# A change to a kernel

A Trainium2 kernel in raw Bass. Each change is traced through the code before it is run; then its result is given, and at the end why.

## The inputs

From the reference program:

~~~python
D_MODEL = 1024
BATCH = 1
SEQ = 512
DEPTH = 2
DEC_BATCH = 8
DEC_SEQ = 1
PAST_LEN = 4096
PAGE_SIZE = 128
N_ATT_LAYERS = (DEPTH + 1) // 2
N_CONV_LAYERS = DEPTH // 2
ATT_WIDTH = D_MODEL // 2
N_ATT_HEADS = 4
ATT_HD = ATT_WIDTH // (2 * N_ATT_HEADS)
Q_BLOCK = 128
N_BUCKETS = 32
MAX_DISTANCE = 128
RG_WIDTH = D_MODEL // 2
RG_BLOCKS = 8
RG_BD = RG_WIDTH // RG_BLOCKS
RG_CONV = 4
RG_C = 8.0
SC_WIDTH = D_MODEL
SC_CONV = 3
N_KEYS = 128
N_EXPERTS = N_KEYS * N_KEYS
PEER_HEADS = 8
PEER_KDIM = 256
PEER_TOPK = 16
PEER_BLOCK = 256
EPS = 1e-6
SPLIT_A = (ATT_WIDTH, 2 * ATT_WIDTH, 3 * ATT_WIDTH, 3 * ATT_WIDTH + RG_WIDTH)
IN_A_WIDTH = 3 * ATT_WIDTH + 2 * RG_WIDTH
kernel_name = "hybrid_diffattn_rglru_shortconv_peer_step"
~~~

The reference program's inputs, by name, type and shape:

~~~text
x_prompt: float32 [1, 512, 1024]
x_sample: float32 [8, 1, 1024]
cache_k: float32 [1, 320, 128, 4, 128]
cache_v: float32 [1, 320, 128, 4, 128]
page_table: int32 [8, 32]
state_rglru_h: float32 [1, 8, 512]
state_rglru_conv: float32 [1, 8, 3, 512]
state_sconv: float32 [1, 8, 2, 1024]
rel_bias: float32 [32, 4]
norm_mix: float32 [2, 1024]
norm_ffn: float32 [2, 1024]
norm_final: float32 [1024]
w_in_a: float32 [1, 1024, 2560]
w_out_a: float32 [1, 1024, 1024]
lambda_q1: float32 [1, 64]
lambda_k1: float32 [1, 64]
lambda_q2: float32 [1, 64]
lambda_k2: float32 [1, 64]
subln_g: float32 [1, 128]
rg_conv_w: float32 [1, 4, 512]
rg_conv_b: float32 [1, 512]
rg_wa: float32 [1, 8, 64, 64]
rg_ba: float32 [1, 512]
rg_wi: float32 [1, 8, 64, 64]
rg_bi: float32 [1, 512]
rg_lambda: float32 [1, 512]
w_in_c: float32 [1, 1024, 3072]
sc_conv_w: float32 [1, 3, 1024]
w_out_c: float32 [1, 1024, 1024]
peer_wq: float32 [2, 1024, 2048]
peer_keys: float32 [2, 8, 2, 128, 128]
peer_u: float32 [2, 16384, 1024]
peer_v: float32 [2, 16384, 1024]
~~~

## The kernel

This version passes the check below. Parts that the changes do not touch are left out, as marked.

~~~python
import math
from contextlib import ExitStack
import concourse.bass as bass
import numpy as np
from concourse import mybir
# ... lines 6 to 11 stand in the diff
P = 128
D = 1024
KD = D // P
SEQ = 512
TILES = SEQ // P
DEC = 8
TOK = SEQ + DEC
# ... lines 19 to 28 left out
BUCKETS = 32
PH = 8
TOPK = 16
NKEY = 128
NEXP = NKEY * NKEY
HC = 2 * PH
SEL = PH * TOPK
# ... lines 36 to 45 left out
SUB = GP // P
PSLOTS = 4
GSLOTS = 8
GBODY = 2 * GSLOTS
LAST = SEL // GBODY
GRP = 4
DT = 2
GT = TILES - DT
NCH = NEXP // P
RANGES = 4
CH = NCH // RANGES
CB = 4
OT = DT * P // CH
# ... lines 59 to 64 stand in the diff
    exact = BUCKETS // 2
    n = np.maximum(dist, 0)
    nf = np.maximum(n, 1).astype(np.float32)
    far = exact + (np.log(nf / np.float32(exact)) / np.float32(math.log(128 / exact))
                   * np.float32(BUCKETS - exact)).astype(np.int32)
    return np.where(n < exact, n, np.minimum(far, BUCKETS - 1))
def shape_constants():
    j = np.arange(SEQ + P - 1)
    oh = np.zeros((BUCKETS + 1, SEQ + P - 1), np.float32)
    dist = SEQ - 1 - j
    ok = dist >= 0
    oh[bucket(dist)[ok], j[ok]] = 1.0
    oh[BUCKETS, ~ok] = 1.0
    b = bucket(PAST - np.arange(PAST))
    assert (b[:-GP] == BUCKETS - 1).all()
    ohd = np.zeros((BUCKETS, SUB + 1, P), np.float32)
    ohd[BUCKETS - 1, SUB, :] = 1.0
    for i in range(SUB):
        ohd[b[-GP + i::SUB], i, np.arange(P)] = 1.0
    ident = np.eye(P, dtype=np.float32)
    sel = np.zeros((DEC, DEC, P), np.float32)
    for i in range(DEC):
        sel[i, i] = 1.0
    part = np.arange(P)
    rep = (part[None, :] % DEC == np.arange(DEC)[:, None]).astype(np.float32)
    small = np.zeros((P, 16 + 16 + DEC + P + 1), np.float32)
    small[:, 40 + P] = part % (P // PG)
# ... lines 92 to 98 stand in the diff
    def __call__(self, ins):
        self.n += 1
        ins.then_inc(self.sem, 1)
        self.eng.wait_ge(self.sem, self.n)
    def clear(self):
        self.eng.sem_clear(self.sem)
        self.n = 0
# ... lines 106 to 116 left out
def attention_order():
    order = []
    for turn in range(DEC + 1):
        for tick in range(NG):
# ... lines 121 to 123 left out
            if turn < DEC and tick in (0, 2, 4, 6):
                order.append(({0: "maximum", 2: "spread", 4: "subtract", 6: "sum"}[tick], turn))
# ... lines 126 to 146 left out
def program(nc, ins, outs, ctx):
    def sb(name, shape, dt=F32):
        return ctx.enter_context(nc.sbuf_tensor(name, shape, dt))
    def sem(name):
        return ctx.enter_context(nc.semaphore(name))
    xs = sb("xs", [P, TILES + 1, D])
    hn = sb("hn", [P, TILES + 1, D])
    hT = sb("hT", [P, KD, TOK])
    gain = sb("gain", [P, D])
    ident = sb("ident", [P, P])
    ones = sb("ones", [P, P])
    rep = sb("rep", [DEC, P])
    small = sb("small", [P, 16 + 16 + DEC + P + 1])
    io128 = small[:, 40:40 + P]
    prm = sb("prm", [P, NPRM])
# ... lines 162 to 168 stand in the diff
        assert off + n <= AREA, (off, shape)
        v = area[:, off:off + n]
        if len(shape) == 2:
            v = v.rearrange("p (a b) -> p a b", a=shape[0])
        elif len(shape) == 3:
            v = v.rearrange("p (a b c) -> p a b c", a=shape[0], b=shape[1])
        return v
    cat = hT
    wr = area[:, 26400:26400 + 2 * KD * BLK].rearrange("p (s k c) -> p s k c", s=2, k=KD)
    lamv = at(24000, 4, HD)
    selb = area[0:DEC, 34600:34600 + DEC * P].rearrange("p (b c) -> p b c", b=DEC)
# ... lines 180 to 189 left out
    pgi = area[:, 35640:35640 + DEC * NG].bitcast(I32)
    pgf = at(35640 + DEC * NG, DEC * NG)
    qb = hn[:, 0:TILES, :].rearrange("p t c -> p (t c)").rearrange("p (b c) -> p b c", b=DEC)
    obs = hn[0:8, 0:TILES, :].rearrange("p t c -> p (t c)").rearrange("p (b c) -> p b c", b=DEC)
# ... lines 194 to 200 left out
    ohs = area[0:BUCKETS + 1, 33700:33700 + SEQ + P - 1]
    rbx = area[0:BUCKETS + 1, 34340:34340 + HEADS]
    rbw = area[0:BUCKETS + 1, 34350:34350 + P]
    bd = hn[:, TILES, 0:(SUB + 1) * 8].rearrange("p (a b) -> p a b", a=SUB + 1)
    ohd = area[0:BUCKETS, 35900:35900 + (SUB + 1) * P].rearrange("p (a b) -> p a b", a=SUB + 1)
    rbs = hn[0:BUCKETS, TILES, 400:404]
    rb0 = hn[0:DEC, TILES, 408:412]
    snew = hn[0:DEC, TILES, 512:1024]
    sn8 = hn[0:DEC, TILES, 416:424]
    sdg = hn[0:DEC, TILES, 432:496]
# ... lines 211 to 221 left out
    cxd = at(8272, KD, DEC, SCC)
    bgT = at(8464, KD, TOK)
    cvT = at(12624, KD, TOK)
    wqs = [at(j * KD * BLK, KD, BLK) for j in range(4)]
    keys = at(16384, HC, NKEY)
    pq = at(18432, 2, HC, P)
    sc = at(22528, HC, NKEY)
# ... lines 229 to 261 stand in the diff
    e2oh = [at(22528 + i * OT * P, OT, P) for i in range(2)]
# ... lines 263 to 269 stand in the diff
    dve_steps, act_steps, pool_steps = sem("dve_steps"), sem("act_steps"), sem("pool_steps")
    consts = sem("consts")
    x_landed = sem("x_landed")
    gain_landed = sem("gain_landed")
    gain_used = sem("gain_used")
    weights_landed = [sem("weights_landed0"), sem("weights_landed1")]
    weights_used = sem("weights_used")
# ... lines 277 to 337 left out
    A_Q = 2 * (TILES + 1) + TILES + 1 + DEC
    A_QB = 2 * (TILES + 1) + 3 * (TILES + 1) + 2 * 2 * RB + 2 * TILES + DEC + 1
    A_PEER = 2 * (TILES + 1) + PH + 1 + HC // 4 * (2 * TILES - 1) + DT + 2
    A_CG = A_QB + 2 * HEADS + 2 * HEADS * TILES + 4 * RB + A_PEER + 2 * (TILES + 1) + 2 * KD
    A_BG = A_CG + 2 * KD
    GROUPS = GT * 2 * SEL // GRP + 2 * PH // GRP
    n_stores = [0]
# ... lines 345 to 351 stand in the diff
        sp.dma_start(h0s[:, :, :], ins["h0"]).then_inc(state_landed, 16)
        sp.dma_start(xd[:, :, :, 0:RGC - 1], ins["rgbuf"]).then_inc(state_landed, 16)
        x3 = ins["x_prompt"].rearrange("(t p) d -> p t d", p=P)
        sp.dma_start(xs[:, 0:TILES, :], x3).then_inc(x_landed, 16)
        sp.dma_start(xs[0:DEC, TILES, :], ins["x_sample"]).then_inc(x_landed, 16)
        for i in range(PG):
            sp.dma_start(pgi[i * (P // PG):(i + 1) * (P // PG), :],
                         ins["page_table"][i:i + 1, :].broadcast_to([P // PG, DEC * NG])).then_inc(page_table_landed, 16)
        nblk = [0]
        def weight(k=1):
            for _ in range(k):
# ... lines 363 to 400 left out
        assert nblk[0] == len(W_ORDER)
        y3 = outs["y_prompt"].rearrange("(t p) d -> p t d", p=P)
        for t in range(TILES + 1):
            sp.wait_ge(normed, 4 * (TILES + 1) + t + 1)
            dst = y3[:, t, :] if t < TILES else outs["y_sample"]
            sp.dma_start(dst, hn[0:rows(t), t, :]).then_inc(stored, 16)
# ... lines 407 to 410 left out
    def _(pool):
# ... lines 412 to 426 left out
        def group(l, what, idx, half):
            for i in range(GRP):
                r = half * GRP + i
                pool.indirect_dma_start(ring[r], None, ins[what + str(l)],
                                        bass.IndirectOffsetOnAxis(ap=idx[:, i:i + 1], axis=0)).then_inc(rows_landed[half], 16)
        def gathers(l, what, tile_ix, g0):
            with pool.Fori(0, LAST) as i:
                pool.sem_clear(pool_steps)
                for n in range(GBODY // GRP):
                    if n % 2 == 0:
                        o = n // 2 * GSLOTS
                        pool.tensor_copy(ixs[:, o:o + GSLOTS], tile_ix[:, bass.ds(i * GBODY + o, GSLOTS)])\
                            .then_inc(pool_steps, 1)
                    wait_apart(pool, go, row_groups_free, i * (GBODY // GRP) + (g0 + n + 1))
                    pool.wait_ge(pool_steps, n // 2 + 1)
                    group(l, what, ixs[:, n * GRP:(n + 1) * GRP], n % 2)
        for l in range(2):
            base = l * GROUPS
            pool.wait_ge(mixer_steps, 5 + l)
            pool.memset(pqd, 0.0).then_inc(zeros_ready, 1)
            pool.wait_ge(chosen, l * (TILES + 2) + 2)
            for n, what in enumerate(("peer_u", "peer_v")):
                for half in range(2):
                    pool.wait_ge(row_groups_free, base + 2 * n + half + 1)
                    group(l, what, dix[:, half * GRP:(half + 1) * GRP], half)
            for t in reversed(range(GT)):
                pool.wait_ge(chosen, l * (TILES + 2) + (3 if t == GT - 1 else 6))
                g0 = base + DG + (GT - 1 - t) * 2 * SEL // GRP
                gathers(l, "peer_u", eix[:, t, :], g0)
                gathers(l, "peer_v", eix[:, t, :], g0 + SEL // GRP)
    @block.tensor
    def _(pe):
        na, nv, nb = [0], [0], [0]
        turns = [4, 0]
        def abank():
            g = na[0]
            na[0] += 1
# ... lines 464 to 476 left out
        def wblock():
            n = nb[0]
            nb[0] += 1
            pe.wait_ge(weights_landed[n % 2], 16 * (n // 2 + 1))
            return wr[:, n % 2, :, :]
        def transposes(norm):
            for t in range(TILES + 1):
                r = rows(t)
                pe.wait_ge(normed, norm * (TILES + 1) + t + 1)
                for k0 in range(0, KD, 4):
                    b = abank()
                    for k in range(4):
                        m = pe.transpose(b[:, k * P:k * P + r], hn[0:r, t, (k0 + k) * P:(k0 + k + 1) * P],
                                         ident[0:r, 0:r])
                    m.then_inc(act_bank_full, 1)
        def natural(bank_of, ready, lhs):
# ... lines 493 to 498 left out
            pe.wait_ge(ready, (na if bank_of is abank else nv)[0])
            pe.sem_inc(weights_used, 1)
        def tlayout(bank_of, ready, counter):
            w = wblock()
            for c in range(BLK // P):
                for half in range(2):
                    b = bank_of()
                    for k in range(KD):
                        m = pe.matmul(b[:, 0:HALF], w[:, k, c * P:(c + 1) * P], hT[:, k, half * HALF:(half + 1) * HALF],
                                      start=(k == 0), stop=(k == KD - 1))
# ... lines 509 to 515 stand in the diff
        pe.sem_inc(gates_in_psum, 2)
        transposes(0)
        pe.wait_ge(act_bank_free, na[0])
        natural(abank, act_bank_full, hT)
        pe.wait_ge(act_bank_free, na[0])
        for b_ in range(DEC):
            b = abank()
            pe.matmul(b[:, :], selb[:, b_, :], z[0:DEC, TILES, 0:AW], start=True, stop=True).then_inc(act_bank_full, 1)
        for _ in range(2):
            natural(abank, act_bank_full, hT)
        for _ in range(2):
            tlayout(abank, act_bank_full, na)
        pe.wait_ge(act_bank_free, na[0])
        for t in range(TILES):
            for part in range(2):
                b = abank()
                for h in range(HEADS):
                    m = pe.transpose(b[:, h * P:(h + 1) * P], z[:, t, part * AW + h * P:part * AW + (h + 1) * P],
                                     ident[:, :])
# ... lines 535 to 537 left out
        for i in range(SUB + 1):
            m = pe.matmul(b[:, i * HEADS:(i + 1) * HEADS], ohd[:, i, :], rbs, start=True, stop=True)
# ... lines 540 to 548 left out
        def maximum(b_):
            pe.wait_ge(dec_maxima, 2 * b_ + 1)
            b = vbank()
            pe.transpose(b[0:8, 0:P], kq[:, 8 * b_:8 * b_ + 8], ident[:, :]).then_inc(dve_bank_full, 1)
# ... lines 553 to 580 left out
        def outputs(n):
# ... lines 582 to 584 left out
            for kb in range(i + 1):
                m = pe.transpose(b[:, kb * P:(kb + 1) * P], wt[:, n % 2, kb * P:(kb + 1) * P], ident[:, :])
            m.then_inc(act_bank_full, 1)
            pe.wait_ge(act_bank_free, na[0])
# ... lines 589 to 605 left out
        for b_ in range(DEC):
            for h in range(HEADS):
                m = pe.matmul(o[:, b_ * 8 + 2 * h:b_ * 8 + 2 * h + 2], obs[:, b_, h * P:(h + 1) * P],
                              ident[0:8, 2 * h:2 * h + 2], start=True, stop=True, skip_group_check=True)
# ... lines 610 to 615 left out
        for c in range(RB):
            pe.wait_ge(conved, c + 1)
            for m_ in range(2):
                for half in range(2):
# ... lines 620 to 623 left out
        for _ in range(2):
            natural(vbank, dve_bank_full, cat)
        def peer(l, norm):
            transposes(norm)
            pe.wait_ge(act_bank_free, na[0])
# ... lines 629 to 693 left out
            pe.wait_ge(act_bank_full, na[0])
# ... lines 695 to 731 left out
            pe.wait_ge(act_bank_free, na[0])
# ... lines 733 to 753 left out
        pe.wait_ge(act_bank_free, na[0])
        for _ in range(2):
            tlayout(abank, act_bank_full, na)
        for _ in range(2):
            tlayout(vbank, dve_bank_full, nv)
        for _ in range(2):
            tlayout(abank, act_bank_full, na)
        pe.wait_ge(mixer_steps, 6)
        for _ in range(2):
# ... lines 763 to 765 left out
    def _(act):
        na = [0]
        step = Chain(act, act_steps)
# ... lines 769 to 785 left out
        act.dma_start(gain[:, :], ins["gain0"].broadcast_to([P, D])).then_inc(gain_landed, 16)
# ... lines 787 to 793 left out
        act.wait_ge(act_bank_full, na[0])
# ... lines 795 to 815 left out
        act.wait_ge(act_bank_free, na[0])
        act.dma_start(ohd, ins["c_ohd"]).then_inc(scalar_dmas, 16)
        act.dma_start(rbs, ins["rel_bias"]).then_inc(scalar_dmas, 16)
        act.dma_start(rb0, ins["rel_bias"][0:1, :].broadcast_to([DEC, HEADS])).then_inc(scalar_dmas, 16)
        act.dma_start(ohs, ins["c_oh"]).then_inc(scalar_dmas, 16)
# ... lines 821 to 828 left out
        for t in range(TILES):
            for part in range(2):
                b = take()
                dst = (qT if part == 0 else kT)[:, :, cols(t)]
                src = b[:, :].rearrange("p (h c) -> p h c", h=HEADS)
                act.mul(dst, src, HD ** -0.5 if part == 0 else 1.0).then_inc(act_bank_free, 1)
# ... lines 835 to 842 left out
        act.wait_ge(act_bank_free, na[0])
        act.wait_ge(scalar_dmas, 16 * 6)
        for h in range(HEADS):
            if h:
                act.wait_ge(act_bank_full, na[0])
            act.copy(rbw, rbx[:, h:h + 1].broadcast_to([BUCKETS + 1, P])).then_inc(act_results, 1)
# ... lines 849 to 855 left out
            act.wait_ge(act_bank_free, na[0])
            act.sem_inc(wide_ready, 1)
        def subtract(b_):
# ... lines 859 to 889 left out
        for c in range(RB):
            for m_, dst in enumerate((gr_, gi_)):
                for half in range(2):
                    b = take()
                    o = PRM["ba" if m_ == 0 else "bi"] + c
                    act.activation(dst[:, c, half * HALF:(half + 1) * HALF], b[:, 0:HALF], ACT.Sigmoid,
                                   bias=prm[:, o:o + 1]).then_inc(act_bank_free, 1)
        act.wait_ge(act_bank_free, na[0])
# ... lines 898 to 908 left out
        def peer(l, norm):
# ... lines 910 to 916 left out
            def last_queries():
                act.wait_ge(zeros_ready, l + 1)
                for h in range(PH):
                    b = take()[:, 0:2 * (P + DEC)].rearrange("p (a c) -> p a c", a=2)
                    step(act.copy(pq[:, 0, 2 * h:2 * h + 2, :], b[:, :, 0:P]))
                    act.copy(pqd[:, :, h, h * DEC:(h + 1) * DEC], b[:, :, P:P + DEC]).then_inc(act_bank_free, 1)
            def scores(turns):
# ... lines 924 to 928 left out
                act.wait_ge(act_bank_free, na[0])
                act.sem_inc(scores_ready, 1)
            def exps(turns, r, nh):
                act.wait_ge(top_scores_ready, l * (TILES + 1) + turns + 1)
                act.activation(s16[0:r, 0:nh, :], s16[0:r, 0:nh, :], ACT.Exp).then_inc(top_exps_ready, 1)
# ... lines 934 to 944 left out
            step(act.copy(scd, b[0:DP, 0:2 * P].rearrange("p (c n) -> p c n", c=2)))
# ... lines 946 to 948 left out
            exps(0, DP, 1)
# ... lines 950 to 953 left out
            act.wait_ge(act_bank_free, na[0])
            act.sem_inc(dec_rows_spread, 1)
            exps(1, P, PH)
            queries(0)
            scores(1)
            act.wait_ge(dots_ready, l * (GT + 1) + 1)
            act.activation(ddot[:, :], ddot[:, :], ACT.Gelu_apprx_tanh).then_inc(act_results, 1)
            queries(1)
            scores(2)
            exps(2, P, PH)
# ... lines 964 to 967 left out
            exps(3, P, PH)
# ... lines 969 to 971 left out
            exps(4, P, PH)
            def gelu(n, c):
                wait_apart(act, go, first_done, n + 5)
                wait_apart(act, go, coefs_ready, n + 1)
                act.activation(ga[:, c % 2, :], ps[c % 2][:, 0:DT * P], ACT.Gelu_apprx_tanh).then_inc(gelu_done, 1)
            for r in range(RANGES):
# ... lines 978 to 983 left out
                if r % 2 == 0:
                    act.wait_ge(dots_ready, l * (GT + 1) + r // 2 + 2)
                    act.activation(dots[:, :], dots[:, :], ACT.Gelu_apprx_tanh).then_inc(act_results, 1)
        def next_gain(n):
            act.wait_ge(gain_used, n)
            act.dma_start(gain[:, :], ins[f"gain{n}"].broadcast_to([P, D])).then_inc(gain_landed, 16)
# ... lines 990 to 993 left out
        act.wait_ge(act_bank_free, na[0])
        act.dma_start(cxd[:, :, :, 0:SCC - 1], ins["sbuf0"]).then_inc(scalar_dmas, 16)
        for dst in (cgT, bgT):
            for j in range(2):
                for c in range(BLK // P):
                    for half in range(2):
                        b = take()
                        act.copy(dst[:, j * 4 + c, half * HALF:(half + 1) * HALF], b[:, 0:HALF]).then_inc(act_bank_free, 1)
# ... lines 1002 to 1011 left out
    def _(dve):
        step = Chain(dve, dve_steps)
# ... lines 1014 to 1021 left out
        def squares(t):
            r = rows(t)
            step(dve.tensor_tensor_reduce(hn[0:r, t, :], xs[0:r, t, :], xs[0:r, t, :], 1.0 / D, EPS,
                                          ALU.mult, ALU.add, st[0:r, 40 + t:41 + t]))
        def norm(left):
# ... lines 1027 to 1034 left out
            for t in range(TILES + 1):
                r = rows(t)
                dve.scalar_tensor_tensor(hn[0:r, t, :], xs[0:r, t, :], st[0:r, 40 + t:41 + t], gain[0:r, :], ALU.mult, ALU.mult)\
# ... lines 1038 to 1040 left out
        def add_out():
            for j in range(2):
                for t in range(TILES + 1):
                    r = rows(t)
                    b = take()
                    x = xs[0:r, t, j * BLK:(j + 1) * BLK]
                    dve.tensor_tensor(x, x, b[0:r, :], ALU.add).then_inc(dve_bank_free, 1)
                    if j == 1:
# ... lines 1049 to 1055 stand in the diff
        lam_ = prm[:, PRM["lam"]:PRM["lam"] + RB]
        step(dve.scalar_tensor_tensor(st[:, 24:28], lam_, -1.0, lam_, ALU.mult, ALU.min))
        dve.sem_inc(lambda_ready, 1)
        dve.sem_inc(key_slots_free, PSLOTS)
        dve.sem_inc(value_slots_free, len(vpages) - 1)
        dve.sem_inc(row_groups_free, 2)
        dve.sem_inc(coefs_ready, 2)
# ... lines 1063 to 1065 left out
        step(dve.tensor_scalar(pgf, pgf, float(P // SUB), small[:, 40 + P:41 + P], ALU.mult, ALU.add))
# ... lines 1067 to 1074 left out
        step(dve.tensor_scalar(t_, y_, 2.0, None, ALU.add))
# ... lines 1076 to 1079 left out
        for k in range(17, 0, -2):
            step(dve.tensor_tensor(t_, t_, q2, ALU.mult))
            step(dve.tensor_scalar(t_, t_, 1.0 / k, None, ALU.add))
        step(dve.tensor_tensor(t_, t_, y_, ALU.mult))
        step(dve.tensor_scalar(y_, prm[:, PRM["lam"]:PRM["lam"] + 4], -1.0, 0.0, ALU.mult, ALU.max))
        step(dve.scalar_tensor_tensor(sp_, t_, 2.0, y_, ALU.mult, ALU.add))
# ... lines 1086 to 1088 left out
        def key_sums(n):
            b_, g = divmod(n, NG)
            dve.wait_ge(dve_steps, product[n])
            dve.tensor_reduce(s[:, b_, g * SUB:(g + 1) * SUB, :].rearrange("p j c -> p (j c)"),
                              pages[n % PSLOTS].rearrange("p g c -> p (g c)").rearrange("p (a d) -> p a d", d=HD),
                              AX.X, ALU.add).then_inc(key_slots_free, 1)
        def keys_(n):
            kp = pages[n % PSLOTS]
            dve.wait_ge(keys_landed[n % PSLOTS], 16 * (n // PSLOTS + 1))
            dve.tensor_tensor(kp, kp, qb[:, n // NG:n // NG + 1, :].broadcast_to([P, SUB, AW]), ALU.mult)\
                .then_inc(dve_steps, 1)
# ... lines 1100 to 1108 left out
        step(dve.tensor_reduce(sn8, snew.rearrange("p (a d) -> p a d", d=HD), AX.X, ALU.add))
        step(dve.scalar_tensor_tensor(sn8.rearrange("p (h c) -> p h c", c=2), sn8.rearrange("p (h c) -> p h c", c=2),
                                      HD ** -0.5, rb0.unsqueeze(2).broadcast_to([DEC, HEADS, 2]), ALU.mult, ALU.add))
        step(dve.memset(s[:, :, PAGES, :], MASK))
        eye = ident[0:DEC, 0:DEC].unsqueeze(2).broadcast_to([DEC, DEC, 8])
        sd = sdg.rearrange("p (b c) -> p b c", b=DEC)
        step(dve.tensor_scalar(sd, eye, -MASK, MASK, ALU.mult, ALU.add))
        step(dve.tensor_tensor(s[0:DEC, :, PAGES, :], sn8.unsqueeze(1).broadcast_to([DEC, DEC, 8]), eye, ALU.mult))
        step(dve.tensor_tensor(s[0:DEC, :, PAGES, :], s[0:DEC, :, PAGES, :], sd, ALU.add))
        dve.wait_ge(act_bank_free, A_QB)
        dve.wait_ge(lambda_exps_ready, 1)
        step(dve.tensor_tensor(st[:, 10:11], st[:, 8:9], st[:, 9:10], ALU.subtract))
        step(dve.tensor_scalar(st[:, 11:12], st[:, 10:11], LAM0, -1.0, ALU.add, ALU.mult))
        step(dve.tensor_scalar(st[:, 12:13], prm[:, PRM["subln"]:PRM["subln"] + 1], 1.0 - LAM0, None, ALU.mult))
        turns[:] = [3, nv[0]]
        dve.sem_inc(value_slots_free, 1)
        def maximum(b_):
# ... lines 1126 to 1129 left out
            dve.tensor_tensor(last, last, bd[:, 0:SUB, :], ALU.add).then_inc(dve_steps, 1)
            dve.tensor_tensor(far, far, bd[:, SUB, :].unsqueeze(1).broadcast_to([P, PAGES - SUB, 8]), ALU.add)\
                .then_inc(dve_steps, 1)
            step.n += 2
            dve.wait_ge(dve_steps, step.n)
            dve.tensor_reduce(kq[:, 8 * b_:8 * b_ + 8], s[:, b_, :, :].rearrange("p j c -> p c j"), AX.X, ALU.max)\
                .then_inc(dec_maxima, 1)
        def spread(b_):
            b = take()
            step(dve.tensor_reduce(st[0:8, 2:3], b[0:8, 0:P], AX.X, ALU.max))
            dve.sem_inc(dve_bank_free, 1)
            dve.tensor_scalar(kq[0:8, 64 + 8 * b_:64 + 8 * b_ + 8], ident[0:8, 0:8], st[0:8, 2:3], None, ALU.mult)\
                .then_inc(dec_maxima, 1)
        def subtract(b_):
            b = take()
            v = s[:, b_, :, :]
            step(dve.tensor_tensor(v, v, b[:, 0:8].unsqueeze(1).broadcast_to([P, PAGES + 1, 8]), ALU.subtract))
            dve.sem_inc(dve_bank_free, 1)
            dve.sem_inc(dec_logits_ready, 1)
        def sum_(b_):
            dve.wait_ge(dec_exps_ready, b_ + 1)
            step(dve.tensor_reduce(kq[:, 8 * b_:8 * b_ + 8], s[:, b_, :, :].rearrange("p j c -> p c j"), AX.X, ALU.add))
        def logits(n):
# ... lines 1153 to 1156 left out
            for c in range(2):
                b = take()
                dve.tensor_tensor(lg[:, n % 2, c, 0:w], b[:, 0:w], bias[:, h, (TILES - 1 - i) * P:SEQ], ALU.add)\
                    .then_inc(dve_bank_free, 1)
            for c in range(2):
                dve.wait_ge(dve_bank_free, nv[0] - 1 + c)
                dve.tensor_reduce(st[:, m + c:m + c + 1], lg[:, n % 2, c, 0:w], AX.X, ALU.max, negate=True)\
                    .then_inc(block_logits_ready, 1)
        def weights(n):
# ... lines 1166 to 1171 left out
            dve.scalar_tensor_tensor(wt[:, n % 2, 0:w], lg[:, n % 2, 1, 0:w], st[:, m + 5:m + 6], l0, ALU.mult, ALU.add)\
                .then_inc(block_weights_ready, 1)
            dve.wait_ge(block_weights_ready, n + 1)
        def headnorm(h):
            b = take()
            step(dve.tensor_scalar(rs, b[:, :], 1.0 / P, EPS, ALU.mult, ALU.add))
# ... lines 1178 to 1182 left out
        mine = dict(keys=keys_, maximum=maximum, spread=spread, subtract=subtract, sum=sum_, logits=logits,
# ... lines 1184 to 1197 left out
        step(dve.tensor_tensor(kq[:, 0:32], kq[:, 0:32], kq[:, 128:160], ALU.add))
        dve.tensor_tensor(kq[:, 32:64], kq[:, 0:32], kq[:, 0:32], ALU.mult).then_inc(mixer_steps, 1)
        b = take()
        step(dve.tensor_scalar(kq[:, 64:96], b[:, 0:32], 1.0 / P, EPS, ALU.mult, ALU.add))
# ... lines 1202 to 1208 left out
        step(dve.memset(kq[0:DP, 0:DP], 0.0))
        step(dve.tensor_copy(kq[0:DP, DP:P], ident[0:DP, 0:DP]))
        dve.wait_ge(outputs_stored, 16 * 4)
        dve.wait_ge(state_landed, 32)
        for c in range(RB):
            for dst, src in ((xc[:, c, 0:SEQ], lambda i: xp[:, c, i:i + SEQ]), (xc[:, c, SEQ:TOK], lambda i: xd[:, c, :, i])):
                o = PRM["conv_w"] + c * RGC
                bb = PRM["conv_b"] + c
                step(dve.tensor_scalar(dst, src(0), prm[:, o:o + 1], prm[:, bb:bb + 1], ALU.mult, ALU.add))
                for i in range(1, RGC):
                    step(dve.scalar_tensor_tensor(dst, src(i), prm[:, o + i:o + i + 1], dst, ALU.mult, ALU.add))
# ... lines 1220 to 1223 left out
        step(dve.tensor_scalar(ua, u, 1.0, None, ALU.add))
        step(dve.reciprocal(ua, ua))
        step(dve.tensor_scalar(ub, u, -1.0, 1.0, ALU.mult, ALU.add))
# ... lines 1227 to 1232 left out
        for c in range(RB):
            step(dve.tensor_tensor_scan(hs[:, c, 0:SEQ], ub[:, c, 0:SEQ], u[:, c, 0:SEQ], 0.0, ALU.mult, ALU.add))
        dve.wait_ge(state_landed, 32)
        step(dve.tensor_tensor(hs[:, :, SEQ:TOK], ub[:, :, SEQ:TOK], h0s[:, :, :], ALU.mult))
        step(dve.tensor_tensor(hs[:, :, SEQ:TOK], hs[:, :, SEQ:TOK], u[:, :, SEQ:TOK], ALU.add))
# ... lines 1238 to 1242 left out
        def choose(r, nh, sc, wait_places, beside=()):
            beside = list(beside)
            every = (5 * 3 * nh) // (len(beside) + 1)
            count = [0]
            def top16(n, row, best, where):
# ... lines 1248 to 1253 left out
                for stage in stages:
                    for i in range(n):
                        if done[i]:
                            dve.wait_ge(dve_steps, done[i])
                        stage(i).then_inc(dve_steps, 1)
                        step.n += 1
                        done[i] = step.n
                        count[0] += 1
                        if beside and count[0] % every == 0:
                            beside.pop(0)()
                dve.wait_ge(dve_steps, step.n)
            top16(2 * nh, lambda i: sc[0:r, i, :], lambda i: v16[0:r, i, :], lambda i: i16[0:r, i, :])
# ... lines 1266 to 1278 stand in the diff
                work()
            n = nh * TOPK
            chosen_s = s16[0:r, 0:nh, :]
            step(dve.tensor_copy(gsum[0:r, 0:nh], s16[0:r, 0:nh, 0]))
# ... lines 1283 to 1305 stand in the diff
            step(dve.tensor_reduce(g, v, AX.X, ALU.add))
            step(dve.reciprocal(g, g))
            step(dve.tensor_tensor(dst, v, g.unsqueeze(2).broadcast_to([r, nh, TOPK]), ALU.mult))
        def onehots(n, c, e2, e1, r, tok):
            wait_apart(dve, go, gates_in_psum, n + 1)
            iota = io128[:, r * CH:(r + 1) * CH].unsqueeze(1).broadcast_to([P, OT, CH])
            dve.tensor_tensor(e2[c % 2], io128[:, :].unsqueeze(1).broadcast_to([P, OT, P]),
                              eT[:, 1, bass.ds(tok, OT)].unsqueeze(2).broadcast_to([P, OT, P]), ALU.is_equal)\
                .then_inc(dve_steps, 1)
            dve.tensor_tensor(e1[c % 2], iota, eT[:, 0, bass.ds(tok, OT)].unsqueeze(2).broadcast_to([P, OT, CH]),
                              ALU.is_equal).then_inc(dve_steps, 1)
            step.n += 2
            dve.wait_ge(dve_steps, step.n)
            dve.tensor_tensor(e1[c % 2], e1[c % 2],
                              eT[:, 2, bass.ds(tok, OT)].unsqueeze(2).broadcast_to([P, OT, CH]), ALU.mult)\
                .then_inc(onehots_ready, 1)
        def peer(l):
# ... lines 1323 to 1325 left out
            choose(DP, 1, scd, lambda: None)
            dve.wait_ge(top_exps_ready, l * (TILES + 1) + 1)
            gates(DP, 1, e2f[0:DP, 1, 0:TOPK].unsqueeze(1))
            dve.sem_inc(chosen, 1)
            b = take()
            step(dve.tensor_copy(dex[:, :], b[:, 0:2 * DK]))
            dve.sem_inc(dve_bank_free, 1)
            step(dve.tensor_copy(dix[:, :], dex[:, 0:DK]))
            dve.sem_inc(chosen, 1)
            def tile(turns, beside=()):
                step.clear()
                dve.wait_ge(scores_ready, l * (TILES + 1) + turns + 1)
                choose(P, PH, sc, lambda: dve.wait_ge(indices_turned, 1 + l * DT + (turns > 2) + (turns > 3)), beside)
                dve.wait_ge(top_exps_ready, l * (TILES + 1) + turns + 1)
                gates(P, PH, coef.rearrange("p (h k) -> p h k", h=PH))
            def keep(t):
                step(dve.tensor_copy(gt[:, t, :], coef))
                step(dve.tensor_copy(eix[:, t, :], e2f[:, 0, :]))
# ... lines 1344 to 1347 left out
            for k in range(DK):
                if k % GRP == 0:
                    dve.wait_ge(rows_landed[k // GRP], 64 * (l * (GROUPS // 2) + 1))
                step(dve.tensor_tensor_reduce(ring[k], ring[k], xrep, 1.0, 0.0, ALU.mult, ALU.add, ddot[:, k:k + 1]))
# ... lines 1352 to 1354 left out
            dve.wait_ge(act_results, HEADS + l * (GT + 1) + 1)
            step(dve.tensor_tensor(dcf, ddot, dex[:, DK:2 * DK], ALU.mult))
            step(dve.tensor_tensor(dw, small[:, 32:32 + DEC].unsqueeze(1).broadcast_to([P, DK, DEC]),
                                   dcf.unsqueeze(2).broadcast_to([P, DK, DEC]), ALU.mult))
# ... lines 1359 to 1361 left out
            for c in range(2):
                b = take()
                x = xs[0:DEC, TILES, c * 512:(c + 1) * 512]
                dve.tensor_tensor(x, x, b[0:DEC, :], ALU.add).then_inc(dve_bank_free, 1)
            dve.wait_ge(dve_bank_free, nv[0])
            def group(n, wait):
                def work():
                    if wait:
                        dve.wait_ge(indices_turned, 1 + l * DT + n * OT // P + 1)
# ... lines 1371 to 1373 left out
            half = CH // 2
            tile(3, [group(n, n == 0) for n in range(half)])
            dve.sem_inc(chosen, 1)
            tile(4, [group(n, n == half) for n in range(half, CH)])
# ... lines 1378 to 1380 left out
            for r in range(RANGES):
                t, values = TILES - 1 - r // 2, r % 2 == 1
                acc = (xs[:, t, :], hn[:, t, :])
                if values:
                    dve.wait_ge(act_results, HEADS + l * (GT + 1) + r // 2 + 2)
                    step(dve.tensor_tensor(coef[:, :], dots[:, :], gt[:, t - DT, :], ALU.mult))
                    step(dve.memset(acc[1], 0.0))
                dve.wait_ge(gates_in_sbuf, l * NCH + (r + 1) * CH + 2)
                with dve.Fori(0, CH // CB) as j:
                    step.clear()
                    if values:
                        step(dve.tensor_copy(d16[:, :], coef[:, bass.ds(j * GBODY, GBODY)]))
                    for c in range(CB):
# ... lines 1394 to 1401 left out
                        half = c % 2
                        base = l * (GROUPS // 2) + DG // 2 + r * (SEL // GSLOTS)
                        wait_apart(dve, go, rows_landed[half], j * 128 + 64 * (base + c // 2 + 1))
                        for i in range(GRP):
                            row, q = ring[half * GRP + i], c * GRP + i
                            if not values:
                                m = dve.tensor_tensor_reduce(row, row, hn[:, t, :], 1.0, 0.0, ALU.mult, ALU.add,
                                                             d16[:, q:q + 1])
                                if i < GRP - 1:
                                    m.then_inc(dve_steps, 1)
# ... lines 1412 to 1477 left out
def kernel(**a):
# ... lines 1479 to 1495 left out
    prm = np.zeros((P, NPRM), np.float32)
# ... lines 1497 to 1518 left out
    for name, shape in OUTS.items():
        outs[name] = nc.dram_tensor(name, shape, F32, kind="ExternalOutput").ap()
# ... lines 1521 to 1532 left out
~~~

## The check

Each version is built for the chip and then run in the instruction-level simulator with its race detector on. The run must end, and the outputs must be finite and agree with the reference within bounds. A version can fail by a data race, a semaphore race, a deadlock, NaN or inf, wrong values, a read of memory that it has not written, or a refusal by the build. The simulator fills memory that was never written with NaN and refuses most reads of bytes that still belong to an earlier tile.

## Change 1, to the kernel above

~~~diff
--- before.py
+++ after.py
@@ -6,6 +6,7 @@
 F32 = mybir.dt.float32
 I32 = mybir.dt.int32
 U32 = mybir.dt.uint32
+BF16 = mybir.dt.bfloat16
 ALU = mybir.AluOpType
 ACT = mybir.ActivationFunctionType
 AX = mybir.AxisListType
@@ -59,6 +60,10 @@
 DP = DEC * PH
 DK = DEC * SEL // P
 DG = 2 * DK // GRP
+CAND = ((0, 1, 16), (1, 3, 8), (4, 12, 4))
+NCAND = sum(na * nb for _, na, nb in CAND)
+assert all((a + 1) * (nb + 1) > TOPK for a0, na, nb in CAND for a in range(a0, a0 + na))
+PLACES = [0] + [16 + 8 * a for a in range(3)] + [40 + 4 * a for a in range(12)]
 PRM = dict(conv_w=0, conv_b=16, ba=20, bi=24, lam=28, subln=32, sconv=33)
 NPRM = 33 + KD * SCC
 def bucket(dist):
@@ -92,7 +97,10 @@
     small[:, 40:40 + P] = np.arange(P)
     small[:, 0:16] = np.arange(16)
     small[:, 32:32 + DEC] = part[:, None] % DEC == np.arange(DEC)[None, :]
-    return {"c_oh": oh, "c_ohd": ohd, "c_ident": ident, "c_sel": sel, "c_rep": rep, "c_small": small}
+    places = np.zeros((P, 2, TOPK, TOPK), np.float32)
+    places[:, 0] = np.array(PLACES, np.float32)[None, :, None]
+    places[:, 1] = np.arange(TOPK, dtype=np.float32)[None, :, None]
+    return {"c_places": places, "c_oh": oh, "c_ohd": ohd, "c_ident": ident, "c_sel": sel, "c_rep": rep, "c_small": small}
 class Chain:
     def __init__(self, eng, sem):
         self.eng, self.sem, self.n = eng, sem, 0
@@ -162,7 +170,8 @@
     h0s = sb("h0s", [P, RB, DEC])
     st = sb("st", [P, 64])
     kq = sb("kq", [P, 160])
-    AREA = 36860
+    places = sb("places", [P, 2, TOPK, TOPK], BF16)
+    AREA = 36640
     area = sb("area", [P, AREA])
     def at(off, *shape):
         n = math.prod(shape)
@@ -229,33 +238,39 @@
     v16 = at(24832, HC, TOPK)
     i16 = area[:, 25088:25344].bitcast(U32).rearrange("p (a b) -> p a b", a=HC)
     i16f = at(25344, HC, TOPK)
-    cand = at(25600, PH, 256)
+    cand = at(25600, PH, NCAND)
+    hot = [area[:, 25600 + i * 1024:25600 + (i + 1) * 1024].bitcast(BF16).rearrange("p (h j k) -> p h j k", h=PH, j=TOPK)
+           for i in range(2)]
     s16 = at(27648, PH, TOPK)
     c16 = area[:, 27776:27904].bitcast(U32)
     chi = area[:, 27904:28032].bitcast(U32)
     clo = area[:, 28032:28160].bitcast(U32)
-    hif = at(28160, SEL)
-    lof = at(28288, SEL)
-    e1f = at(28416, SEL)
-    e2f = at(28544, 2, SEL)
-    e2s = at(28808, SEL)
-    gsum = at(28800, PH)
+    c8 = area[:, 28160:28288].bitcast(U32)
+    i1b, i2b = (area[:, 25088 + i * 64:25088 + (i + 1) * 64].bitcast(BF16).rearrange("p (h j) -> p h j", h=PH)
+                for i in range(2))
+    pfb, lob = (area[:, 25216 + i * 64:25216 + (i + 1) * 64].bitcast(BF16) for i in range(2))
+    pland = at(24300, 2 * TOPK * TOPK)
+    e1f = at(28288, SEL)
+    e2f = at(28416, 2, SEL)
+    gsum = at(28672, PH)
+    e2s = at(28680, SEL)
+    lof = e1f
     scd = area[0:DP, 24576:24576 + 2 * NKEY].rearrange("p (c n) -> p c n", c=2)
-    pqd = at(35820, 2, PH, DP)
+    pqd = at(35616, 2, PH, DP)
     e2o0 = [at(8192 + i * OT * P, OT, P) for i in range(2)]
     e1o0 = [at(10240 + i * OT * CH, OT, CH) for i in range(2)]
-    eT = at(29000, 3, DT * P)
-    eix = area[:, 29768:29768 + GT * SEL].bitcast(I32).rearrange("p (a b) -> p a b", a=GT)
-    gt = at(30024, GT, SEL)
-    dots = at(30280, SEL)
-    coef = at(30408, SEL)
-    d16 = at(30536, GBODY)
-    ixs = area[:, 30552:30568].bitcast(I32)
-    dex = at(30568, 2 * DK)
-    dix = area[:, 30584:30592].bitcast(I32)
-    ddot = at(30592, PH)
-    dcf = at(30600, PH)
-    dw = at(30608, PH, DEC)
+    eT = at(28808, 3, DT * P)
+    eix = area[:, 29576:29576 + GT * SEL].bitcast(I32).rearrange("p (a b) -> p a b", a=GT)
+    gt = at(29832, GT, SEL)
+    dots = at(30088, SEL)
+    coef = at(30216, SEL)
+    d16 = at(30344, GBODY)
+    ixs = area[:, 30360:30376].bitcast(I32)
+    dex = at(30376, 2 * DK)
+    dix = area[:, 30392:30400].bitcast(I32)
+    ddot = at(30400, PH)
+    dcf = at(30408, PH)
+    dw = at(30416, PH, DEC)
     G = [at(i * CH * DT * P, CH, DT * P) for i in range(2)]
     us = [at(16384 + i * D, KD, P) for i in range(4)]
     vs = [at(20480 + i * D, D) for i in range(2)]
@@ -263,7 +278,7 @@
     e1oh = [at(24576 + i * OT * CH, OT, CH) for i in range(2)]
     ga = at(25088, 2, DT * P)
     cT = at(25600, 2, DT * P)
-    ring = [at(30700 + i * D, D) for i in range(6)] + [hn[:, i, :] for i in range(2)]
+    ring = [at(30488 + i * D, D) for i in range(6)] + [hn[:, i, :] for i in range(2)]
     xrep = gain[:, :]
     ps = [ctx.enter_context(nc.psum_tensor(f"ps{i}", [P, 512], F32)) for i in range(8)]
     go = sem("go")
@@ -345,7 +360,7 @@
     @block.sync
     def _(sp):
         for c, v in (("c_ident", ident[:, :]), ("c_sel", selb[:, :, :]), ("c_rep", rep[:, :]),
-                     ("c_small", small[:, :]), ("prm", prm[:, :])):
+                     ("c_small", small[:, :]), ("prm", prm[:, :]), ("c_places", pland)):
             sp.dma_start(v, ins[c]).then_inc(consts, 16)
         for i, n in enumerate(("lambda_q1", "lambda_k1", "lambda_q2", "lambda_k2")):
             sp.dma_start(lamv[:, i, :], ins[n].broadcast_to([P, HD])).then_inc(consts, 16)
@@ -509,7 +524,7 @@
                     m.then_inc(ready, 1)
             pe.wait_ge(ready, counter[0])
             pe.sem_inc(weights_used, 1)
-        pe.wait_ge(consts, 16 * 9)
+        pe.wait_ge(consts, 16 * 10)
         pe.wait_ge(go, 1)
         pe.sem_inc(first_done, 4)
         pe.sem_inc(second_done, 2)
@@ -1049,7 +1064,8 @@
                         dve.wait_ge(dve_bank_free, nv[0])
                         squares(t)
         step(dve.memset(st[:, :], 1.0))
-        dve.wait_ge(consts, 16 * 9)
+        dve.wait_ge(consts, 16 * 10)
+        step(dve.tensor_copy(places[:, :, :, :].rearrange("p a j k -> p (a j k)"), pland))
         for i in range(2):
             step(dve.tensor_tensor_reduce(lamv[:, 2 * i, :], lamv[:, 2 * i, :], lamv[:, 2 * i + 1, :], 1.0, 0.0,
                                           ALU.mult, ALU.add, st[:, 8 + i:9 + i]))
@@ -1266,13 +1282,22 @@
             if nh == PH:
                 dve.sem_inc(scores_used, 1)
             dve.tensor_copy(i16f[0:r, 0:2 * nh, :], i16[0:r, 0:2 * nh, :]).then_inc(dve_steps, 1)
-            for h in range(nh):
-                dve.tensor_tensor(cand[0:r, h, :].rearrange("p (a b) -> p a b", a=TOPK),
-                                  v16[0:r, 2 * h, :].unsqueeze(2).broadcast_to([r, TOPK, TOPK]),
-                                  v16[0:r, 2 * h + 1, :].unsqueeze(1).broadcast_to([r, TOPK, TOPK]), ALU.add)\
+            vv = v16[0:r, 0:2 * nh, :].rearrange("p (h c) j -> p h c j", c=2)
+            place = 0
+            for a0, na, nb in CAND:
+                dve.tensor_tensor(cand[0:r, 0:nh, place:place + na * nb].rearrange("p h (a b) -> p h a b", a=na),
+                                  vv[:, :, 0, a0:a0 + na].unsqueeze(3).broadcast_to([r, nh, na, nb]),
+                                  vv[:, :, 1, 0:nb].unsqueeze(2).broadcast_to([r, nh, na, nb]), ALU.add)\
                     .then_inc(dve_steps, 1)
-            step.n += nh + 1
+                place += na * nb
+            step.n += len(CAND) + 1
             dve.wait_ge(dve_steps, step.n)
+            ii = i16f[0:r, 0:2 * nh, :].rearrange("p (h c) j -> p h c j", c=2)
+            dve.tensor_copy(i2b[0:r, 0:nh, :], ii[:, :, 1, :]).then_inc(dve_steps, 1)
+            dve.tensor_copy(i1b[0:r, 0:nh, 0], ii[:, :, 0, 0]).then_inc(dve_steps, 1)
+            dve.tensor_tensor(i1b[0:r, 0:nh, 1:TOPK], ii[:, :, 0, 1:TOPK], ii[:, :, 0, 0:TOPK - 1], ALU.subtract)\
+                .then_inc(dve_steps, 1)
+            step.n += 3
             top16(nh, lambda h: cand[0:r, h, :], lambda h: s16[0:r, h, :],
                   lambda h: c16[0:r, h * TOPK:(h + 1) * TOPK])
             for work in beside:
@@ -1283,23 +1308,43 @@
             step(dve.tensor_tensor(chosen_s, chosen_s, gsum[0:r, 0:nh].unsqueeze(2).broadcast_to([r, nh, TOPK]),
                                    ALU.subtract))
             dve.sem_inc(top_scores_ready, 1)
-            dve.tensor_scalar(chi[0:r, 0:n], c16[0:r, 0:n], 4, None, ALU.logical_shift_right).then_inc(dve_steps, 1)
-            dve.tensor_scalar(clo[0:r, 0:n], c16[0:r, 0:n], 15, None, ALU.bitwise_and).then_inc(dve_steps, 1)
+            places_of = c16[0:r, 0:n]
+            dve.tensor_copy(pfb[0:r, 0:n], places_of).then_inc(dve_steps, 1)
+            for dst, bits in ((chi, 3), (clo, 4), (c8, 8)):
+                dve.tensor_scalar(dst[0:r, 0:n], places_of, bits, None, ALU.bitwise_and).then_inc(dve_steps, 1)
+            step.n += 4
+            dve.wait_ge(dve_steps, step.n)
+            wait_places()
+            shape = [r, nh, TOPK, TOPK]
+            def by_head(v):
+                return v[0:r, 0:n].rearrange("p (h k) -> p h k", h=nh)
+            dve.tensor_tensor(hot[0][0:r, 0:nh], by_head(pfb).unsqueeze(2).broadcast_to(shape),
+                              places[0:r, 0, :, :].unsqueeze(1).broadcast_to(shape), ALU.is_ge).then_inc(dve_steps, 1)
+            step(dve.scalar_tensor_tensor(lof[0:r, 0:n], places_of, 40.0, clo[0:r, 0:n], ALU.is_lt, ALU.mult))
+            dve.scalar_tensor_tensor(e2s[0:r, 0:n], places_of, 16.0, c8[0:r, 0:n], ALU.is_lt, ALU.mult)\
+                .then_inc(dve_steps, 1)
+            step.n += 1
+            dve.tensor_tensor(hot[0][0:r, 0:nh], hot[0][0:r, 0:nh], i1b[0:r, 0:nh, :].unsqueeze(3).broadcast_to(shape),
+                              ALU.mult).then_inc(dve_steps, 1)
+            step.n += 1
+            dve.wait_ge(dve_steps, step.n - 1)
+            step(dve.tensor_tensor(lof[0:r, 0:n], lof[0:r, 0:n], e2s[0:r, 0:n], ALU.add))
+            step(dve.tensor_tensor(lob[0:r, 0:n], lof[0:r, 0:n], chi[0:r, 0:n], ALU.add))
+            step(dve.tensor_tensor(hot[1][0:r, 0:nh], by_head(lob).unsqueeze(2).broadcast_to(shape),
+                                   places[0:r, 1, :, :].unsqueeze(1).broadcast_to(shape), ALU.is_equal))
+            step(dve.tensor_tensor(hot[1][0:r, 0:nh], hot[1][0:r, 0:nh],
+                                   i2b[0:r, 0:nh, :].unsqueeze(3).broadcast_to(shape), ALU.mult))
+            for j in (8, 4, 2):
+                for half in range(2):
+                    v = hot[half][0:r, 0:nh]
+                    dve.tensor_tensor(v[:, :, 0:j, :], v[:, :, 0:j, :], v[:, :, j:2 * j, :], ALU.add).then_inc(dve_steps, 1)
+                step.n += 2
+                dve.wait_ge(dve_steps, step.n)
+            for half, dst in enumerate((e1f, e2s)):
+                v = hot[half][0:r, 0:nh]
+                dve.tensor_tensor(by_head(dst), v[:, :, 0, :], v[:, :, 1, :], ALU.add).then_inc(dve_steps, 1)
             step.n += 2
             dve.wait_ge(dve_steps, step.n)
-            dve.tensor_copy(hif[0:r, 0:n], chi[0:r, 0:n]).then_inc(dve_steps, 1)
-            dve.tensor_copy(lof[0:r, 0:n], clo[0:r, 0:n]).then_inc(dve_steps, 1)
-            step.n += 2
-            dve.wait_ge(dve_steps, step.n)
-            wait_places()
-            big = cand[0:r, 0:nh, :].rearrange("p h (k j) -> p h k j", j=TOPK)
-            flat = cand[0:r, 0:nh, :].rearrange("p h (k j) -> p (h k) j", j=TOPK)
-            for half, (pos, dst) in enumerate(((hif, e1f[0:r, 0:n]), (lof, e2s[0:r, 0:n]))):
-                step(dve.tensor_tensor(flat, pos[0:r, 0:n].unsqueeze(2).broadcast_to([r, n, TOPK]),
-                                       small[0:r, 0:16].unsqueeze(1).broadcast_to([r, n, TOPK]), ALU.is_equal))
-                idx = i16f[0:r, 0:2 * nh, :].rearrange("p (h c) j -> p h c j", c=2)[:, :, half, :]
-                step(dve.tensor_tensor(big, big, idx.unsqueeze(2).broadcast_to([r, nh, TOPK, TOPK]), ALU.mult))
-                step(dve.tensor_reduce(dst, flat, AX.X, ALU.add))
             step(dve.scalar_tensor_tensor(e2f[0:r, 0, 0:n], e1f[0:r, 0:n], float(NKEY), e2s[0:r, 0:n], ALU.mult, ALU.add))
         def gates(r, nh, dst):
             v, g = s16[0:r, 0:nh, :], gsum[0:r, 0:nh]
~~~

### Trace

1. Hunks in diff order.
   - `BF16` alias; `CAND`, `NCAND`, an assert and `PLACES`.
   - A new constant `c_places`, shape [128, 2, 16, 16].
   - A new SBUF tensor `places` in bf16; `AREA` falls from 36860 to 36640.
   - Offsets move: `cand` narrows; `hot`, `c8`, `i1b`, `i2b`, `pfb`, `lob`, `pland` are new; `e1f`, `e2f`, `gsum`, `e2s`, `eT` through `dw`, `pqd` and `ring` shift; `lof` becomes `e1f`.
   - SP loads `pland`; the waits on `consts` rise from 16*9 to 16*10 on PE and DVE; DVE copies `pland` to `places`.
   - `choose`: 3 block additions replace `nh` outer sums, and three copies make `i1b`/`i2b`.
   - `choose`, second part: masks, two one-hot arrays and a tree of adds replace the shift, compare and reduce; `dve_steps` bookkeeping is rewritten.

2. Candidate table. The blocks give 1*16 + 3*8 + 12*4 = 88 = `NCAND`. The assert is tightest at a=0, 1*17 > 16, then 2*9 and 5*5. `PLACES` is 0, 16, 24, 32, 40, 44, ..., 84: 16 entries, matching the running `place` of 0, 16, 40. The second position is p&15 below 16, p&7 below 40 and p&3 above, because 16 and 40 are multiples of 8 and 4. The formula (p&3) + (p<40)(p&4) + (p<16)(p&8) gives that.

3. Space. Printed tensors in bytes: `xs` 20480, `hn` 20480, `hT` 16640, `gain` 4096, `ident`, `ones` and `rep` 1536, `small` 676, `prm` 228, `h0s` 128, `st` 256, `kq` 640, `places` 1024, `area` 146560. The sum is 212744, under 208 KiB = 212992. The Trainium skill's SBUF page gives about 208 KiB usable. The total fits narrowly, so far as the allocations are printed.

4. Overlaps inside `area`. `hot[0]` is 25600 to 26624 and `hot[1]` runs to 27648, where `s16` starts. `c8` 28160, `e1f` 28288, `e2f` 28416, `gsum` 28672, `e2s` 28680 and `eT` 28808 each begin where the previous ends. `dw` ends at 30480, before `ring` at 30488. `ring[5]` is 35608 to 36632 and `pqd` 35616 to 36640; formerly both began at 35820, so the shared slot is still `ring[5]` alone, and `pqd` ends exactly at `AREA`.

5. Does `i1b` over `i16` lose data? `i16f` is copied from `i16`, then `step.n += len(CAND) + 1` (4) counts that copy and three additions, and `dve.wait_ge(dve_steps, step.n)` precedes the writes to `i1b` and `i2b`. Those three writes add 3 and are counted as 3; the closing wait of `top16` covers them. That use is ordered.

6. `consts`. SP issues 6 + 4 = 10 DMAs, so 160, and both printed waits say 16*10. `pland` at 24300 to 24812 clears `lamv`, which ends at 24256 if HD is 64. Other early users of that range are in lines left out. The DMA pairs a flat [128, 512] with [128, 2, 16, 16], equal in elements; the Trainium skill does not say whether differing shapes are refused.

7. Now the counter in the rewritten tail. `Chain.__call__` does `self.n += 1`, increments by 1 and waits for `self.n`. Let the count be B after the four operations `pfb`, `chi`, `clo`, `c8`, which add 4 and are counted by `step.n += 4`, then waited for. Next:
   - `hot[0]` `is_ge`: increment B+1; `step.n` remains B.
   - `step(... lof ...)`: increment B+2; `step.n` becomes B+1 and the wait is for B+1, so only `is_ge` is known finished.
   - `e2s`: increment B+3; `step.n += 1` gives B+2.
   - `hot[0]` multiply: increment B+4; `step.n += 1` gives B+3. Its input from `is_ge` is covered by B+1.
   - `dve.wait_ge(dve_steps, step.n - 1)` waits for B+2.

8. Four increments, three counts. Does B+2 cover the inputs of the next line? It reads `lof` and `e2s`. `lof` is B+2, so it is covered; `e2s` is B+3 and is not. The intervening multiply adds time but no wait. Could engine order alone suffice? The Trainium skill's VectorE page says the drain between two DVE operations does not make a same-engine read after write safe, and asks for a semaphore. It adds that one intervening operation cured the measured case; that is timing, and the next reads have no such spacing.

9. The lag persists. `lof` addition is B+5, and its `step` waits for B+4: the multiply only. The very next instruction, `step(dve.tensor_tensor(lob..., lof..., chi...))`, reads the `lof` just written, with nothing between. Its own increment is B+6 while the wait is B+5, so the `is_equal` reading `lob` follows `lob` unawaited, and the multiply into `hot[1]` follows `is_equal` unawaited. In the tree, j=8 adds two increments and waits one short, leaving the `hot[1]` addition open when j=4 reads it; the final wait leaves `e2s` open when `e2f` is formed. Does `step.clear` mend this? It comes only after `choose` has ended, and itself clears a counter whose last increment was not awaited.

10. Reach. The first call, `choose(DP, 1, scd, lambda: None)`, runs this path with `beside` empty, so nothing adds counts. Every schedule passes it.

11. Precision of the tree. The differences in `i1b` lie within ±127 and are exact in bf16. After j=8 a value is a sum of two, at most 254 in size, still exact. After j=4 it can reach nearly 500, and after j=2 more; odd values above 256 do not fit bf16, so some `e1f` could be off by one. This is a second, data-dependent weakness that could give wrong expert rows; its effect against the bounds cannot be computed from the printed lines.

12. Operand forms. The comparisons have three free dimensions, as the removed `big` multiply had; u32 inputs to arithmetic convert to fp32 and are small. Nothing here points to a refusal.

13. Weighing. The certain fault is the uncounted `is_ge` increment: every later wait in `choose` is one short, so dependent VectorE operations run back to back without a semaphore that covers them. With the race detector on, the first is met at the `lof` addition reading `e2s`, or at the latest at `lob` reading `lof`. The bf16 tree rounding and possible stale values rank behind it. The forecast is a data race on SBUF.

Verdict before the run: it fails with a data race (chance of passing: 6 in 100).

### Result

The version failed with a data race.

~~~text
RaceCondition: Single-core race (core 0)
READ(area) without proper synchronization with prior op WRITE(area) which is DVE instruction #630, but this READ is only synchronized with DVE instructions through #629.
Prior Instruction I-10784 : DVE TensorScalarPtr wait:S[dve_steps]>=29 out=[dt.float32@area_set+28680:[[36640, 64], [1, 16]]] in=[dt.uint32@area_set+27776:[[36640, 64], [1, 16]], 16, dt.uint32@area_set+28160:[[36640, 64], [1, 16]]] op0=AluOpType.is_lt reverse0=False op1=AluOpType.mult reverse1=False apply_transpose=False is_tensor_scalar_addr=False is_scalar_tensor_tensor=True is_tensor_tensor_scan=False negate_second_output=False  update:S[dve_steps]++1
Current Instruction I-10787 : DVE TensorTensor wait:S[dve_steps]>=30 out=[dt.float32@area_set+28288:[[36640, 64], [1, 16]]] in=[dt.float32@area_set+28288:[[36640, 64], [1, 16]], dt.float32@area_set+28680:[[36640, 64], [1, 16]]] op=AluOpType.add  update:S[dve_steps]++1
~~~

## Trying a fix

Steps 7 and 8 found it. With B = 28, instruction #630 (I-10784) writes `e2s` at 28680 and raises the count to 31; I-10787 reads it after a wait for 30. The uncounted `is_ge` must be counted; doing so there realigns every later wait.

~~~diff
--- before.py
+++ after.py
@@ -1321,4 +1321,5 @@
             dve.tensor_tensor(hot[0][0:r, 0:nh], by_head(pfb).unsqueeze(2).broadcast_to(shape),
                               places[0:r, 0, :, :].unsqueeze(1).broadcast_to(shape), ALU.is_ge).then_inc(dve_steps, 1)
+            step.n += 1
             step(dve.scalar_tensor_tensor(lof[0:r, 0:n], places_of, 40.0, clo[0:r, 0:n], ALU.is_lt, ALU.mult))
             dve.scalar_tensor_tensor(e2s[0:r, 0:n], places_of, 16.0, c8[0:r, 0:n], ALU.is_lt, ALU.mult)\
~~~

With B = 28 the `lof` step waits for 30, `e2s` brings 31 and the multiply 32, so `step.n - 1` is 31 and covers `e2s`. The later steps and the tree then wait for their full counts. No wait exceeds the increments issued, so no deadlock arises, and no space is added. The remaining risks are rounding of bf16 partial sums above 256 and a hidden fault in later phases; a pass is more likely. Chance of passing: 80 in 100.

The patched version stopped with an error in the simulator.

~~~text
ValueError: Out of bounds access - some indices were bigger than the bounds check: 16383. The first is 16472 as a uint32, in I-1443.
~~~

### A second try, on top of the first

The race is gone; the weakness of step 11, which it hid, likely shows. 16472 is 128·128 + 88, and a row of 128 lies one past the largest key, 127. `hot[0]` holds masked differences of keys. `for j in (8, 4, 2)` adds elements 8, 4 and 2 apart, so unrelated differences meet: four can reach nearly 500 in size, while bf16 holds only even integers from 256 to 512. One rounded partial sum turns 127 into 128. The tree is at fault, not the bf16 arrays. Neighbours must be added instead: the mask covers a prefix of positions, so a sum over adjacent ones telescopes to a key, or to a difference of two keys, at most 127 in size, hence exact. The last addition then joins elements 0 and 8 in fp32. Any order suits `hot[1]`, which has one nonzero term.

~~~diff
--- before.py
+++ after.py
@@ -1336,13 +1336,14 @@
             step(dve.tensor_tensor(hot[1][0:r, 0:nh], hot[1][0:r, 0:nh],
                                    i2b[0:r, 0:nh, :].unsqueeze(3).broadcast_to(shape), ALU.mult))
-            for j in (8, 4, 2):
+            for c in (2, 4, 8):
                 for half in range(2):
-                    v = hot[half][0:r, 0:nh]
-                    dve.tensor_tensor(v[:, :, 0:j, :], v[:, :, 0:j, :], v[:, :, j:2 * j, :], ALU.add).then_inc(dve_steps, 1)
+                    v = hot[half][0:r, 0:nh].rearrange("p h (j c) k -> p h j c k", c=c)
+                    dve.tensor_tensor(v[:, :, :, 0, :], v[:, :, :, 0, :], v[:, :, :, c // 2, :], ALU.add)\
+                        .then_inc(dve_steps, 1)
                 step.n += 2
                 dve.wait_ge(dve_steps, step.n)
             for half, dst in enumerate((e1f, e2s)):
                 v = hot[half][0:r, 0:nh]
-                dve.tensor_tensor(by_head(dst), v[:, :, 0, :], v[:, :, 1, :], ALU.add).then_inc(dve_steps, 1)
+                dve.tensor_tensor(by_head(dst), v[:, :, 0, :], v[:, :, 8, :], ALU.add).then_inc(dve_steps, 1)
             step.n += 2
             dve.wait_ge(dve_steps, step.n)
~~~

The levels add element 1 to 0, 2 to 0 and 4 to 0 within groups of 2, 4 and 8, leaving totals at 0 and 8. Every partial sum stays within 127 in size, so the rows are exact and the index cannot pass 16383. Each level still has two increments and one wait, and no space changes. The new risks are the five-dimensional view and a wrong index with some other cause. A pass is likely. Chance of passing: 82 in 100.

The patched version passed the check.

The runs confirm both cures: counting `is_ge` removed the race, and adding neighbours removed the index above 16383. Both are needed, adding no order beyond the intended and keeping the mask, the bf16 arrays and the tree. That a row of 128 arose from 127 in one rounding was inferred; no run printed a row. The new order in `hot[1]` was not tested alone. The patched version was not run on a chip.

## Why change 1 failed

What decides the race is that the wait for 30 does not cover `e2s`; the Trainium skill's VectorE page says that the drain between two VectorE operations does not make a same-engine read after write safe. Before the change every increment there was counted. The `lob` addition reads `lof` from the instruction directly before it, so a chip is likely harmed too (not run).

For the second fault, every stored partial sum must fit its dtype. The removed reduction met one nonzero term, in fp32.

The trace in hindsight. No step that bears on the verdict is false. Step 1 is loose in two places: two copies and a subtraction, not three copies, make `i1b` and `i2b`, and `hot[0]`, made with `is_ge`, is a mask over a run of places, not a one-hot array. Steps 7 and 8 decided it. Step 9's one-short waits recount correctly; the first run stopped before testing them, and its remark on the clear leans partly on left-out lines.

That run got as far as `choose`, so the build accepted the space of step 3, the flat `pland` DMA doubted in step 6 and the operands of step 12.

Step 11's bf16 rounding was a second real fault, ranked behind the race in step 13. It showed once the race was gone, and more harshly than as a wrong row: the index left its range and the simulator stopped. The patched version does not have it.

To carry over. When a hand-kept count of semaphore increments is rewritten, pair each `then_inc` with the line that counts it and check that each wait covers the last producer of every operand, since program order on VectorE does not. When a sum of differences is stored in bf16, bound each partial sum in the order in which it is formed.
